# A change to a kernel

A Trainium2 kernel in raw Bass for eight cores. Each change is traced through the code before it is run; then its result is given, and at the end why.

## The inputs

From the reference program:

~~~python
D_MODEL = 1024
BATCH = 2
SEQ = 8192
DEPTH = 1
CHUNK = 64
MIX_WIDTH = D_MODEL
A_WIDTH = MIX_WIDTH // 2
B_WIDTH = MIX_WIDTH - A_WIDTH
GMLP_BLOCK = 128
A_HEADS = 4
A_HEAD_DIM = A_WIDTH // A_HEADS
CONV_WIDTH = 31
FFN_HIDDEN = ((8 * D_MODEL + 3 * 256 - 1) // (3 * 256)) * 256
IN_WIDTH = 2 * A_WIDTH + 2 * B_WIDTH
RMS_EPS = 1e-6
LN_EPS = 1e-5
def setup_inputs(seed: int = 0) -> dict:
    key = jax.random.key(seed)
    ks = jax.random.split(key, 20)
    f32 = jnp.float32
    d = D_MODEL
    inp = {}
    inp['x'] = jax.random.normal(ks[0], (BATCH, SEQ, d), f32)
    inp['norm1_g'] = 1.0 + 0.05 * jax.random.normal(ks[1], (d,), f32)
    inp['w_in'] = jax.random.normal(ks[2], (d, IN_WIDTH), f32) * d ** -0.5
    inp['gmlp_ln_g'] = 1.0 + 0.05 * jax.random.normal(ks[3], (A_WIDTH,), f32)
    inp['gmlp_ln_b'] = 0.02 * jax.random.normal(ks[4], (A_WIDTH,), f32)
    inp['gmlp_w_s'] = jax.random.normal(ks[5], (A_HEADS, GMLP_BLOCK, GMLP_BLOCK), f32) * GMLP_BLOCK ** -0.5
    inp['gmlp_b_s'] = 1.0 + 0.1 * jax.random.normal(ks[6], (A_HEADS, GMLP_BLOCK), f32)
    inp['conv_w'] = jax.random.normal(ks[7], (CONV_WIDTH, B_WIDTH), f32) * CONV_WIDTH ** -0.5
    inp['conv_b'] = 0.02 * jax.random.normal(ks[8], (B_WIDTH,), f32)
    inp['conv_ln_g'] = 1.0 + 0.05 * jax.random.normal(ks[9], (B_WIDTH,), f32)
    inp['conv_ln_b'] = 0.02 * jax.random.normal(ks[10], (B_WIDTH,), f32)
    inp['w_out'] = jax.random.normal(ks[11], (MIX_WIDTH, d), f32) * MIX_WIDTH ** -0.5
    inp['norm2_g'] = 1.0 + 0.05 * jax.random.normal(ks[12], (d,), f32)
    inp['w_gate'] = jax.random.normal(ks[13], (d, FFN_HIDDEN), f32) * d ** -0.5
    inp['w_up'] = jax.random.normal(ks[14], (d, FFN_HIDDEN), f32) * d ** -0.5
    inp['w_down'] = jax.random.normal(ks[15], (FFN_HIDDEN, d), f32) * FFN_HIDDEN ** -0.5
    inp['final_norm_g'] = 1.0 + 0.05 * jax.random.normal(ks[16], (d,), f32)
    return inp
~~~

## The kernel

This version passes the check below. Parts that the changes do not touch are left out, as marked.

~~~python
import numpy as np
from contextlib import ExitStack
import concourse.bass as bass
import concourse.mybir as mybir
from concourse.bass_utils import run_bass_kernel_spmd
F32 = mybir.dt.float32
BF16 = mybir.dt.bfloat16
AF = mybir.ActivationFunctionType
ALU = mybir.AluOpType
NCORES = 8
D = 1024
TOK = 2048
NT = TOK // 128
NG = 4
FH = 2816
PORTIONS = [5, 5, 4, 4, 4]
NP = len(PORTIONS)
OFFS = [sum(PORTIONS[:p]) for p in range(NP + 1)]
NPC = max(PORTIONS)
HEAD = 2
UNITS = [(p, g) for p in range(NP - 2) for g in range(NG)] + [(p, g) for p in (NP - 2, NP - 1) for g in range(NG - 1)]
UNITS += [(NP - 2, NG - 1), (NP - 1, NG - 1)]
NU = len(UNITS)
CHUNKS = [sum(PORTIONS[p] for p, _ in UNITS[:ui]) for ui in range(NU + 1)]
FINAL = 4 * (NU - 5)
LAST = [(NU - 2, c) for c in range(PORTIONS[NP - 2])] + [(NU - 1, c) for c in range(PORTIONS[NP - 1])]
HALO = 32
CW = 31
QUADS = 8
HSC = 540
RMS_EPS = 1e-6
LN_EPS = 1e-5
C_LG, C_LB, C_CB, C_GT, C_LNB, C_CWQ, C_ID, C_ID32 = 0, 4, 8, 12, 16, 20, 148, 276
C_END = 308
SEMS = (
    "d_cpk", "d_g1", "d_xh", "d_x0", "d_x1", "d_x2", "d_x3", "d_wb0", "d_wb1", "d_wb2", "d_wb3", "d_wv0", "d_wv1", "d_wu", "d_wst", "d_bs", "d_wout",
    "d_g2", "d_g3", "d_wa_0", "d_wa_1", "d_wb_0", "d_wb_1", "d_wm", "d_wd_0", "d_wd_1", "d_hsth", "d_hst0", "d_hst1", "d_hst2", "d_hst3", "d_hs0", "d_hs1",
    "d_T0", "d_T1", "d_y0", "d_y1", "d_y2", "d_y3", "d_yh",
    "a_warm", "a_bs", "a_sq1", "a_T", "a_gv", "a_gu", "a_th", "a_thh", "a_cT", "a_cn", "a_si", "a_sq2", "a_sl", "a_sq3", "a_lh", "a_std",
    "v_small", "v_grow", "v_cw", "v_wst", "v_ones", "v_bias", "v_xs", "v_glu", "v_gluh", "v_vst", "v_vn", "v_tmp", "v_ya", "v_cst",
    "v_res", "v_act", "v_acc", "v_lh", "v_eps", "v_r3", "v_out",
    "p_T", "p_g", "p_bs", "p_rs", "p_zh", "p_zb", "p_zv", "p_sp", "p_zu", "p_cv", "p_E1", "p_E2", "p_F", "p_gu", "p_dn", "p_lh",
    "g_half", "g_eps", "g_r1", "g_rv", "g_rc", "g_nc", "g_r2", "g_r3",
)
def build_program():
    nc = bass.Bass("TRN2", target_bir_lowering=False)
    def din(name, shape, dt=F32):
        return nc.dram_tensor(name, list(shape), dt, kind="ExternalInput").ap()
    x_d = din("x", [TOK, D])
    xh_d = din("xh", [HALO, D])
    win_d = din("w_in", [128, 4 * 4096])
    wout_d = din("w_out", [8, 128, D])
    wg_d = din("w_gate", [128, FH * 8])
    wu_d = din("w_up", [128, FH * 8])
    wd_d = din("w_down", [128, FH // 128 * D])
    rows_d = din("rows", [128, 3 * D])
    bsb_d = din("bsb", [128, 512])
    cpk_d = din("cpk", [128, C_END])
    wst_d = din("wst", [128, 512])
    y_d = nc.dram_tensor("y", [TOK, D], F32, kind="ExternalOutput").ap()
    h_d = nc.dram_tensor("h_scratch", [512, HALO + TOK], BF16, kind="Internal").ap()
# ... lines 62 to 66 left out
    ARENA_BYTES = 212000
    with ExitStack() as stack:
        arena = stack.enter_context(nc.sbuf_tensor("arena", [128, ARENA_BYTES // 2], BF16))
        psall = stack.enter_context(nc.psum_tensor("psall", [128, 4096], F32))
        s = {n: stack.enter_context(nc.semaphore(n)) for n in SEMS}
        top = [0]
        def place(off, shape, dt):
            n = int(np.prod(shape[1:]))
            ap = arena[:, off // 2:(off + n * (4 if dt == F32 else 2)) // 2]
            if dt == F32:
                ap = ap.bitcast(F32)
            if len(shape) == 3:
                ap = ap.rearrange("p (a b) -> p a b", a=shape[1])
            return ap
        def region(nbytes):
            off = top[0]
            top[0] = off + (nbytes + 63) // 64 * 64
            assert top[0] <= ARENA_BYTES, top[0]
            return off
        def sb(shape, dt):
            return place(region(int(np.prod(shape[1:])) * (4 if dt == F32 else 2)), shape, dt)
        def bank(i, n=512):
            return psall[:, i * 512:i * 512 + n]
        def bank16(i):
            return bank(i).bitcast(BF16)
        xres = sb([128, NT, D], F32)
        o_slot = [region(8192) for _ in range(2)]
        xsT = [place(o, [128, 8, 512], BF16) for o in o_slot]
        cT = [place(o, [128, 4, 512], F32) for o in o_slot]
        o_win = region(32768)
        win_f = place(o_win, [128, 4 * 4096], BF16)
        win_b = win_f[:, 0:8192].rearrange("p (k c n) -> p k c n", k=4, c=8)
        win_v = win_f[:, 8192:12288].rearrange("p (c n) -> p c n", c=8)
        win_u = win_f[:, 12288:16384].rearrange("p (c n) -> p c n", c=8)
        o_wout = region(16384)
        wout_f = place(o_wout, [128, 8 * D], BF16)
        wout = wout_f.rearrange("p (c n) -> p c n", c=8)
        hs = sb([128, 16, HSC], BF16)
        o_cw = region(8192)
        cw = place(o_cw, [128, 16 * QUADS, 32], BF16)
        cpk = sb([128, C_END], F32)
        identb = sb([128, 128], BF16)
# ... lines 109 to 112 left out
        o_xs = region(4096)
        xs = [place(o_xs + 2048 * i, [128, D], BF16) for i in range(2)]
        o_v = region(8192)
        vb = [place(o_v + 2048 * i, [128, 512], F32) for i in range(2)]
        vn = [place(o_v + 4096 + 1024 * j, [128, 512], BF16) for j in range(4)]
        o_u = region(10240)
        uT = [place(o_u + 2048 * i, [128, 512], F32) for i in range(2)]
        tmp = place(o_u + 4096, [128, 512], F32)
        hst = [place(o_u + 6144 + 1024 * i, [128, 512], BF16) for i in range(2)]
        sig = [sb([128, 512], F32) for _ in range(2)]
        junk = sb([128, D], BF16)
        o_out = region(16384)
        yaT = [place(o_out + 4096 * i, [128, 4, 512], BF16) for i in range(2)]
        cn = [place(o_out + 8192 + 1024 * j, [128, 512], BF16) for j in range(4)]
        yTb = place(o_out + 12288, [128, 4, 512], BF16)
        xh = place(o_v, [128, D], F32)
        xsTh = place(o_out + 12288, [128, 8, HALO], BF16)
        wstf = tmp.rearrange("p (h i) -> p h i", h=4)
        bsb = uT[0].rearrange("p (h i) -> p h i", h=4)
        ones = uT[1][:, 0:128]
        g1row = place(o_out, [128, D], F32)
        bsrow = place(o_out + 4096, [128, 512], F32)
        sigh = place(o_out + 8192, [128, 128], F32)
        hsth = place(o_out + 8704, [128, 128], BF16)
        hst2 = cn[2:4]
        hnT = [xsT[0], place(o_v, [128, 8, 512], BF16), xsT[1], place(o_cw, [128, 8, 512], BF16)]
        o_ffn = [o_win, o_wout]
        wgb = [place(o, [128, NPC * 1024], BF16) for o in o_ffn]
        wub = [place(o + NPC * 2048, [128, NPC * 1024], BF16) for o in o_ffn]
        wdb = [place(o + NPC * 4096, [128, NPC * D], BF16) for o in o_ffn]
        actT = [place(o_u + 5120 * i, [128, NPC, 512], BF16) for i in range(2)]
        sl = sig
        g3row = place(o_xs, [128, D], F32)
        ot = [place(o_out + 4096 * i, [128, D], F32) for i in range(4)]
        identf = cpk[:, C_ID:C_ID + 128]
        ss1, ss2, ss3 = stats[:, 0:17], stats[:, 17:33], stats[:, 33:49]
        r1, r2, r3 = stats[:, 49:66], stats[:, 66:82], stats[:, 82:98]
        mvv, mvc = stats[:, 98:130], stats[:, 130:162]
        rv, rc = stats[:, 162:178], stats[:, 178:194]
        bnv = [stats[:, 194 + 6 * i:200 + 6 * i] for i in range(2)]
        bnc = [stats[:, 206 + 6 * i:212 + 6 * i] for i in range(2)]
        eps = [stats[:, 218 + i:219 + i] for i in range(2)]
        nc_ = stats[:, 224:240]
        half = stats[:, 220:221]
        ss3h = stats[:, 221:222]
        ss3e = stats[:, 222:223]
        std = stats[:, 223:224]
        HALO_N = 4
        def tile_of(t):
            return t if t < 4 else t + 1
        def dma_T(n):
            return s[f"d_T{n % 2}"], 16 * ((n - HALO_N - 1) // 2 + 1)
        def glu_of(g, k):
            return 4 * g + k
        def staging(m):
            if m in (2, 3):
                return hst2[m - 2], s[f"d_hst{m}"], 16
            return hst[m % 2], s[f"d_hst{m % 2}"], 16 * ((m - 4) // 2 + 2 if m >= 4 else 1)
        def load_count(p):
            return p // 2 + 1
        ZB_BANKS = [(2, 3), (4, 5), (2, 3), (4, 5)]
        ZV_BANKS = [2, 3, 4, 5]
        E1_BANKS = [6, 7, 0, 1]
        E2_BANKS = [6, 6, 7, 7]
        SP_BANKS = [0, 1, 0, 1]
        ZU_BANKS = [2, 3, 2, 3]
        F_BANKS = [4, 6, 4, 6]
        F3_BANKS = [0, 6, 0, 6]
        PG_BANKS, PU_BANKS = [2, 3], [4, 5]
        PD_BANKS = [6, 0]
        def sync_program(sp):
            def load_x_first(t):
                sp.dma_start(out=xres[:, t, :], in_=x_v[:, t, :]).then_inc(s[f"d_x{t}"], 16)
# ... lines 186 to 193 left out
            sp.dma_start(out=wstf[:], in_=wst_d.rearrange("p (h i) -> p h i", h=4)).then_inc(s["d_wst"], 16)
            def load_x(t):
                sp.dma_start(out=xres[:, t, :], in_=x_v[:, t, :]).then_inc(s[f"d_x{t % 4}"], 16)
            def store_h(g, k):
                m = glu_of(g, k)
                lo = HALO + 512 * g
                sp.wait_ge(s["v_glu"], m + 1)
                buf, done, _ = staging(m)
                sp.dma_start(out=h_d[128 * k:128 * k + 128, lo:lo + 512], in_=buf).then_inc(done, 16)
            def load_hs(g, hf):
                for k in (2 * hf, 2 * hf + 1):
                    _, done, value = staging(glu_of(g, k))
                    sp.wait_ge(done, value)
                if g == 0:
                    sp.wait_ge(s["d_hsth"], 16)
                else:
                    sp.wait_ge(s["p_cv"], 4 * (g - 1) + 2 * hf + 2)
                for sh in range(4):
                    lo = 512 * g + HALO - 28 - sh
                    sp.dma_start(out=hs[32 * sh:32 * sh + 32, 8 * hf:8 * hf + 8, :],
                                 in_=h_v[:, 8 * hf:8 * hf + 8, lo:lo + HSC]).then_inc(s[f"d_hs{hf}"], 16)
            def transpose_tile(n):
                sp.wait_ge(s["v_xs"], n + 1)
                if n <= NT:
                    g, j = (n - 1) // 4, (n - 1) % 4
                    out = xsT[g % 2]
                    if g >= 2:
                        sp.wait_ge(s["p_E1"], 4 * (g - 1))
                else:
                    g, j = (n - 1 - NT) // 4, (n - 1) % 4
                    out = hnT[g]
                    if g != 1:
                        sp.wait_ge(s["p_E1"], {0: 12, 2: 16, 3: 16}[g])
                    else:
                        sp.wait_ge(s["p_sp"], 16)
                sp.dma_start_transpose(out=out[:, :, 128 * j:128 * j + 128], in_=xs[n % 2]).then_inc(s[f"d_T{n % 2}"], 16)
            sp.wait_ge(s["d_wb1"], 16)
            sp.wait_ge(s["a_sq1"], 4)
            for k in range(4):
                load_x(4 + k)
            store_h(0, 0)
            store_h(0, 1)
            sp.wait_ge(s["v_gluh"], 1)
            sp.dma_start(out=h_d[:, 0:HALO].rearrange("(k c) t -> c k t", c=128),
                         in_=hsth.rearrange("p (k t) -> p k t", k=4)).then_inc(s["d_hsth"], 16)
            store_h(0, 2)
            transpose_tile(tile_of(4))
            store_h(0, 3)
            transpose_tile(tile_of(5))
            transpose_tile(tile_of(6))
            transpose_tile(tile_of(7))
            load_hs(0, 0)
            load_hs(0, 1)
            for g in range(1, NG):
                if g == NG - 1:
                    sp.wait_ge(s["v_xs"], NT + 1)
                    sp.dma_start(out=grow[:], in_=rows_d[:, D:2 * D]).then_inc(s["d_g2"], 16)
                store_h(g, 0)
                if g == NG - 1:
                    transpose_tile(1 + NT)
                store_h(g, 1)
                if g < NG - 1:
                    for k in range(4):
                        sp.wait_ge(s["a_sq1"], tile_of(4 * g + k) + 1)
                        load_x(4 * g + 4 + k)
                load_hs(g, 0)
                store_h(g, 2)
                if g == NG - 1:
                    transpose_tile(1 + NT + 1)
                store_h(g, 3)
                if g == NG - 1:
                    transpose_tile(1 + NT + 2)
                transpose_tile(1 + NT + 3 if g == NG - 1 else tile_of(4 * g + 4))
                load_hs(g, 1)
                if g < NG - 1:
                    for j in range(1, 4):
                        transpose_tile(tile_of(4 * g + 4 + j))
            for t in range(4, NT):
                transpose_tile(1 + NT + t)
            for n in range(2 * NT - 1, 2 * NT + 1):
                sp.wait_ge(*dma_T(n))
            sp.dma_start(out=g3row[:], in_=rows_d[:, 2 * D:3 * D]).then_inc(s["d_g3"], 16)
            for t in range(NT - 1):
                sp.wait_ge(s["v_out"], t + 1)
                sp.dma_start(out=y_v[:, t, :], in_=ot[t % 4][:]).then_inc(s[f"d_y{t % 4}"], 16)
            sp.wait_ge(s["v_out"], NT)
            sp.dma_start(out=y_v[:, NT - 1, 0:512], in_=ot[3][:, 0:512]).then_inc(s["d_y3"], 16)
            for i in range(4):
                sp.wait_ge(s[f"d_y{i}"], 16 * (NT // 4))
            sp.wait_ge(s["d_yh"], 16)
        def pool_program(gp):
            n_eps = [0]
            def rsqrt(out, var, e, done, npart=128):
                i = n_eps[0] % 2
                gp.tensor_scalar(out=eps[i][0:npart, :], in0=var, scalar1=e, scalar2=1.0, op0=ALU.add,
                                 op1=ALU.mult).then_inc(s["g_eps"], 1)
                n_eps[0] += 1
                gp.wait_ge(s["g_eps"], n_eps[0])
                gp.tensor_tensor(out=out, in0=eps[i][0:npart, :], in1=half[0:npart, :], op=ALU.pow).then_inc(s[done], 1)
            def x_rsqrt(n):
                npart = HALO if n == HALO_N else 128
                gp.wait_ge(s["a_sq1"], n + 1)
                rsqrt(r1[0:npart, n:n + 1], ss1[0:npart, n:n + 1], RMS_EPS, "g_r1", npart)
            def v_rsqrt(t):
                gp.wait_ge(s["v_vst"], t + 1)
                rsqrt(rv[:, t:t + 1], mvv[:, 2 * t + 1:2 * t + 2], LN_EPS, "g_rv")
            def c_rsqrt(t):
                gp.wait_ge(s["v_cst"], t + 1)
                rsqrt(rc[:, t:t + 1], mvc[:, 2 * t + 1:2 * t + 2], LN_EPS, "g_rc")
                gp.wait_ge(s["g_rc"], t + 1)
                gp.tensor_scalar(out=nc_[:, t:t + 1], in0=mvc[:, 2 * t:2 * t + 1], scalar1=rc[:, t:t + 1], scalar2=-1.0,
                                 op0=ALU.mult, op1=ALU.mult).then_inc(s["g_nc"], 1)
            def h_rsqrt(t):
                gp.wait_ge(s["a_sq2"], t + 1)
                rsqrt(r2[:, t:t + 1], ss2[:, t:t + 1], RMS_EPS, "g_r2")
            def y_rsqrt(t):
                gp.wait_ge(s["a_sq3"], t + 1)
                rsqrt(r3[:, t:t + 1], ss3[:, t:t + 1], RMS_EPS, "g_r3")
            def load_gate_up(p):
# ... lines 313 to 318 left out
                for lo, hi, done in parts:
                    if p == 0 and lo == HEAD:
                        gp.wait_ge(s["d_hs1"], 64 * NG)
                    lo, hi = 1024 * lo, 1024 * hi
                    gp.dma_start(out=wgb[b][:, lo:hi], in_=wg_d[:, f0 + lo:f0 + hi]).then_inc(s[done], 16)
                    gp.dma_start(out=wub[b][:, lo:hi], in_=wu_d[:, f0 + lo:f0 + hi]).then_inc(s[done], 16)
            def load_down(p):
                b, n, f0 = p % 2, PORTIONS[p], OFFS[p] * 1024
                if p >= 2:
                    gp.wait_ge(s["p_dn"], 4 * NG * (p - 1))
                gp.dma_start(out=wdb[b][:, 0:1024 * n], in_=wd_d[:, f0:f0 + 1024 * n]).then_inc(s[f"d_wd_{b}"], 16)
            def load_win(lo, hi, done):
                gp.dma_start(out=win_f[:, lo:hi], in_=win_d[:, lo:hi]).then_inc(s[done], 16)
# ... lines 332 to 346 left out
            for i in range(NG):
# ... lines 348 to 356 left out
                if i + 1 < NG:
                    for j in range(4):
                        x_rsqrt(1 + 4 * (i + 1) + j)
                else:
                    gp.wait_ge(s["p_zu"], 4 * NG)
                    load_gate_up(0)
# ... lines 363 to 378 left out
        def tensor_program(pe):
            held = {}
            def wait_bank(*banks):
                for b in banks:
                    if b in held:
                        pe.wait_ge(*held[b])
            def transposes(n, b, npart=128):
                wait_bank(b)
                pe.wait_ge(s["v_xs"], n + 1)
                for dc in range(8):
                    ins = pe.transpose(out=bank16(b)[:, dc * 128:dc * 128 + npart],
                                       in_=xs[n % 2][0:npart, dc * 128:(dc + 1) * 128],
                                       identity=identb[0:npart, 0:npart])
                ins.then_inc(s["p_T"], 1)
                held[b] = (s["a_T"], n + 1)
            def z_b(g, k):
                m = glu_of(g, k)
                pe.wait_ge(s[f"d_wb{k}"], 16)
                bg, ba = ZB_BANKS[k]
                for b, c0 in ((bg, 128), (ba, 0)):
                    wait_bank(b)
                    for dc in range(8):
                        ins = pe.matmul(bank(b), lhsT=win_b[:, k, dc, c0:c0 + 128], rhs=xsT[g % 2][:, dc, :],
                                        start=(dc == 0), stop=(dc == 7))
                    ins.then_inc(s["p_zb"], 1)
                    held[b] = (s["v_glu"], m + 1)
            def z_halo():
                wait_bank(6, 7)
                pe.wait_ge(s["a_T"], HALO_N + 1)
                for k in range(4):
                    pe.wait_ge(s[f"d_wb{k}"], 16)
                    for b, c0 in ((6, 128), (7, 0)):
                        for dc in range(8):
                            ins = pe.matmul(bank(b)[:, HALO * k:HALO * k + HALO], lhsT=win_b[:, k, dc, c0:c0 + 128],
                                            rhs=xsTh[:, dc, :], start=(dc == 0), stop=(dc == 7))
                ins.then_inc(s["p_zh"], 1)
                held[6] = held[7] = (s["v_gluh"], 1)
            def z_v(g, j):
                t, b = 4 * g + j, ZV_BANKS[j]
                wait_bank(b)
                pe.wait_ge(*dma_T(tile_of(t)))
                for dc in range(8):
                    ins = pe.matmul(bank(b), lhsT=xsT[g % 2][:, dc, 128 * j:128 * j + 128], rhs=win_v[:, dc, :],
                                    start=(dc == 0), stop=(dc == 7))
                ins.then_inc(s["p_zv"], 1)
                held[b] = (s["a_gv"], t + 1)
            def spatial(g, h):
                b = SP_BANKS[h]
                wait_bank(b)
                pe.wait_ge(s["v_wst"], 2)
                for j in range(4):
                    pe.wait_ge(s["v_vn"], 4 * g + j + 1)
                    ins = pe.matmul(bank(b)[:, 128 * j:128 * j + 128], lhsT=vn[j][:, 128 * h:128 * h + 128],
                                    rhs=wsT[:, h, :], start=True, stop=True)
                ins.then_inc(s["p_sp"], 1)
                held[b] = (s["v_tmp"], 4 * g + h + 1)
            def z_u(g, h):
                b = ZU_BANKS[h]
                wait_bank(b)
                pe.wait_ge(s["d_wu"], 16)
                for dc in range(8):
                    ins = pe.matmul(bank(b), lhsT=win_u[:, dc, 128 * h:128 * h + 128], rhs=xsT[g % 2][:, dc, :],
                                    start=(dc == 0), stop=(dc == 7))
                ins.then_inc(s["p_zu"], 1)
                held[b] = (s["a_gu"], 4 * g + h + 1)
            def conv(g, k):
                b = k % 2
                wait_bank(b)
                pe.wait_ge(s["v_cw"], 1)
                pe.wait_ge(s[f"d_hs{k // 2}"], 64 * (g + 1))
                for q in range(QUADS):
                    for j in range(4):
                        ins = pe.matmul(bank(b)[32 * j:32 * j + 32, :], lhsT=cw[:, (4 * k + j) * QUADS + q, :],
                                        rhs=hs[:, 4 * k + j, 28 - 4 * q:28 - 4 * q + 512],
                                        start=(q == 0), stop=(q == QUADS - 1), tile_position=(0, 32 * j))
                ins.then_inc(s["p_cv"], 1)
                held[b] = (s["a_cT"], 4 * g + k + 1)
# ... lines 456 to 468 left out
            def stage_E2(g):
                wait_bank(*E2_BANKS)
                for j in range(4):
                    pe.wait_ge(s["a_cn"], 4 * g + j + 1)
                    for k in range(4):
                        b, lo = E2_BANKS[k], 512 * (k % 2)
                        ins = pe.transpose(out=bank16(b)[:, lo + 128 * j:lo + 128 * j + 128],
                                           in_=cn[j][:, 128 * k:128 * k + 128], identity=identb[:])
                        if j == 3:
                            ins.then_inc(s["p_E2"], 1)
                            held[b] = (s["a_si"], 4 * g + k + 1)
# ... lines 480 to 493 left out
            def gate_up(ui, c):
# ... lines 495 to 498 left out
                else:
                    pe.wait_ge(s[f"d_wa_{b}" if c < HEAD else f"d_wb_{b}"], 32 * load_count(p))
                if c == 0:
                    for j in range(4):
# ... lines 503 to 510 left out
            def down(ui, j):
                p, g = UNITS[ui]
                n, bk = PORTIONS[p], PD_BANKS[j % 2]
                wait_bank(bk, bk + 1)
                pe.wait_ge(s[f"d_wd_{p % 2}"], 16 * load_count(p))
                pe.wait_ge(s["v_act"], CHUNKS[ui + 1])
                for hf in range(2):
                    for c in range(n):
                        ins = pe.matmul(bank(bk + hf), lhsT=actT[ui % 2][:, c, 128 * j:128 * j + 128],
                                        rhs=wdb[p % 2][:, 1024 * c + 512 * hf:1024 * c + 512 * hf + 512], start=(c == 0), stop=(c == n - 1))
                ins.then_inc(s["p_dn"], 1)
                held[bk] = held[bk + 1] = (s["v_acc"], 4 * ui + j + 1)
# ... lines 523 to 544 left out
            def keep_warm(n):
                for _ in range(n):
                    pe.matmul(bank(7), lhsT=identb, rhs=identb.unsqueeze(1).broadcast_to([128, 4, 128]), start=True, stop=True)
            pe.wait_ge(s["v_small"], 1)
            def z_v_half(j, hf):
                b = ZV_BANKS[j]
                pe.wait_ge(s[f"d_wv{hf}"], 16)
                if hf == 0:
                    wait_bank(b)
                    pe.wait_ge(s["a_T"], j + 1)
                for dc in range(4 * hf, 4 * hf + 4):
                    ins = pe.matmul(bank(b), lhsT=xsT[0][:, dc, 128 * j:128 * j + 128], rhs=win_v[:, dc, :],
                                    start=(dc == 0), stop=(dc == 7))
                if hf == 1:
                    ins.then_inc(s["p_zv"], 1)
                    held[b] = (s["a_gv"], j + 1)
# ... lines 561 to 580 left out
            for i in range(NG):
                g = i - 1
                if i == 0:
                    for k in range(4):
# ... lines 585 to 591 left out
                        z_b(0, k)
                else:
                    for j in range(4):
                        z_v(i, j)
# ... lines 596 to 625 left out
            for ui in range(2, NU):
                for c in range(PORTIONS[UNITS[ui][0]]):
                    gate_up(ui, c)
                    if c < 4 and ui < NU - 1:
                        down(ui - 1, c)
            for j in range(4):
                down_last(j)
        def scalar_program(act):
            last_square = []
            def square(src, npart, out, done, count):
                if last_square:
                    act.wait_ge(*last_square[-1])
                act.activation(out=junk[0:npart, 0:src.shape[1]], in_=src, func=AF.Square, scale=1.0 / 32.0,
                               accum_out=out).then_inc(s[done], 1)
                last_square.append((s[done], count))
            def x_square(t):
                act.wait_ge(s[f"d_x{t % 4}"], 16 * (t // 4 + 1))
                n = tile_of(t)
                square(xres[:, t, :], 128, ss1[:, n:n + 1], "a_sq1", n + 1)
            def h_square(t):
                act.wait_ge(s["v_res"], t + 1)
                square(xres[:, t, :], 128, ss2[:, t:t + 1], "a_sq2", t + 1)
            def y_square(t):
                if t < NT - 1:
                    act.wait_ge(s["v_acc"], FINAL + t + 1)
                    square(xres[:, t, :], 128, ss3[:, t:t + 1], "a_sq3", t + 1)
                else:
                    act.wait_ge(s["v_lh"], 1)
                    square(xres[:, t, 0:512], 128, ss3[:, t:t + 1], "a_sq3", t + 1)
                    act.wait_ge(s["v_acc"], FINAL + t + 1)
                    square(xres[:, t, 512:1024], 128, ss3h, "a_lh", 1)
            def evacuate(n, b, npart=128):
                act.wait_ge(s["p_T"], n + 1)
                if n == HALO_N:
                    out = xsTh[:]
                else:
                    out = xsT[0][:, :, 128 * n:128 * n + 128]
                act.copy(out=out, in_=bank16(b).rearrange("p (c t) -> p c t", c=8)[:, :, 0:npart]).then_inc(s["a_T"], 1)
            def gelu_v(t):
                act.wait_ge(s["p_zv"], t + 1)
                if t >= 2:
                    act.wait_ge(s["v_vn"], t - 1)
                else:
                    act.wait_ge(s["v_xs"], HALO_N + 1)
                act.activation(out=vb[t % 2], in_=bank(ZV_BANKS[t % 4]), func=AF.Gelu_apprx_tanh).then_inc(s["a_gv"], 1)
            def gelu_u(g, h):
                act.wait_ge(s["p_zu"], 4 * g + h + 1)
                if 4 * g + h >= 2:
                    act.wait_ge(s["v_ya"], 4 * g + h - 1)
                else:
                    act.wait_ge(s["v_bias"], 1)
                act.activation(out=uT[h % 2], in_=bank(ZU_BANKS[h]), func=AF.Gelu_apprx_tanh).then_inc(s["a_gu"], 1)
            def tanh(m, b):
                act.wait_ge(s["p_zb"], 2 * m + 1)
                if m >= 2:
                    act.wait_ge(s["v_glu"], m - 1)
                act.activation(out=sig[m % 2], in_=bank(b), func=AF.Tanh, scale=0.5).then_inc(s["a_th"], 1)
            def evacuate_conv(g, k):
                act.wait_ge(s["p_cv"], 4 * g + k + 1)
                act.activation(out=cT[g % 2][:, k, :], in_=bank(k % 2), func=AF.Identity,
                               bias=cpk[:, C_CB + k:C_CB + k + 1], scale=1.0).then_inc(s["a_cT"], 1)
            def c_normal(t):
                g, j = t // 4, t % 4
                act.wait_ge(s["g_nc"], t + 1)
                if g >= 1:
                    act.wait_ge(s["p_E2"], 4 * g)
                elif j >= 2:
                    act.wait_ge(s[f"d_hst{j}"], 16)
                else:
                    act.wait_ge(s["d_hsth"], 16)
                act.activation(out=cn[j], in_=bank(E1_BANKS[j]), func=AF.Identity, scale=rc[:, t:t + 1],
                               bias=nc_[:, t:t + 1]).then_inc(s["a_cn"], 1)
            def silu_conv(g, k):
                lo = 512 * (k % 2)
                act.wait_ge(s["p_E2"], 4 * g + 2 * (k // 2) + 2)
                if g >= 1:
                    act.wait_ge(s["p_F"], 4 * g)
                act.activation(out=yTb[:, k, :], in_=bank16(E2_BANKS[k])[:, lo:lo + 512], func=AF.Silu,
                               scale=cpk[:, C_LG + k:C_LG + k + 1], bias=cpk[:, C_LB + k:C_LB + k + 1]).then_inc(s["a_si"], 1)
            def silu(ui, c):
                m = CHUNKS[ui] + c
                act.wait_ge(s["p_gu"], 2 * m + 1)
                if m >= 2:
                    act.wait_ge(s["v_act"], m - 1)
                act.activation(out=sl[m % 2], in_=bank(PG_BANKS[m % 2]), func=AF.Silu).then_inc(s["a_sl"], 1)
            act.wait_ge(s["v_ones"], 1)
            act.activation(out=junk[:, 0:128], in_=ones, func=AF.Square, scale=1.0 / 32.0).then_inc(s["a_warm"], 1)
            last_square.append((s["a_warm"], 1))
            x_square(0)
            x_square(1)
            evacuate(0, 0)
            x_square(2)
            evacuate(1, 1)
            act.wait_ge(s["p_bs"], 1)
            act.copy(out=bsb, in_=bank(6).rearrange("p (h i) -> p h i", h=4)).then_inc(s["a_bs"], 1)
            x_square(3)
            evacuate(2, 0)
            act.wait_ge(s["d_xh"], 16)
            square(xh[0:HALO, :], HALO, ss1[0:HALO, HALO_N:HALO_N + 1], "a_sq1", HALO_N + 1)
            evacuate(3, 1)
            evacuate(HALO_N, 0, HALO)
            act.wait_ge(s["d_cpk"], 16)
            for i in range(NG):
                g = i - 1
                for j in range(4):
                    gelu_v(4 * i + j)
                if i == 0:
                    for k in range(4):
                        if k == 3:
                            act.wait_ge(s["p_zh"], 1)
                            act.activation(out=sigh, in_=bank(6, 128), func=AF.Tanh, scale=0.5).then_inc(s["a_thh"], 1)
                        tanh(glu_of(0, k), ZB_BANKS[k][0])
                    x_square(4)
                    x_square(5)
                else:
                    tanh(glu_of(i, 0), ZB_BANKS[0][0])
                    for k in range(4):
                        evacuate_conv(g, k)
                    c_normal(4 * g)
                    tanh(glu_of(i, 1), ZB_BANKS[1][0])
                    c_normal(4 * g + 1)
                    c_normal(4 * g + 2)
                    c_normal(4 * g + 3)
                    tanh(glu_of(i, 2), ZB_BANKS[2][0])
                    for k in range(4):
                        silu_conv(g, k)
                    tanh(glu_of(i, 3), ZB_BANKS[3][0])
                for h in range(4):
                    gelu_u(i, h)
                    if i == 0 and h == 0:
                        x_square(6)
                        x_square(7)
                    if 1 <= i < NG - 1:
                        x_square(4 * (i + 1) + h)
                if i >= 1:
                    for j in range(4):
                        h_square(4 * g + j)
            g = NG - 1
            silu(0, 0)
            silu(0, 1)
            for k in range(4):
                evacuate_conv(g, k)
            silu(0, 2)
            for j in range(4):
                c_normal(4 * g + j)
            silu(0, 3)
            silu(0, 4)
            for k in range(4):
                silu_conv(g, k)
            silu(1, 0)
            for j in range(4):
                h_square(4 * g + j)
            for c in range(1, PORTIONS[0]):
                silu(1, c)
            for ui in range(2, NU):
                for c in range(PORTIONS[UNITS[ui][0]]):
                    silu(ui, c)
                    if c < 4 and NU - 5 <= ui - 1 < NU - 2:
                        y_square(4 * (ui - 1 - NU + 5) + c)
            for j in range(4):
                if j == 2:
                    act.wait_ge(s["a_sq3"], 1)
                    act.activation(out=std, in_=ss3[:, 0:1], func=AF.Sqrt, scale=1.0).then_inc(s["a_std"], 1)
                y_square(NT - 4 + j)
            act.wait_ge(s["a_lh"], 1)
            act.wait_ge(s["v_eps"], 1)
            act.wait_ge(s["a_std"], 1)
            act.activation(out=std, in_=ss3h, func=AF.Sqrt, scale=1.0, bias=ss3e).then_inc(s["a_std"], 1)
            act.wait_ge(s["v_out"], NT + 1)
            act.dma_start(out=y_v[:, NT - 1, 512:1024], in_=ot[3][:, 512:1024]).then_inc(s["d_yh"], 16)
        def vector_program(dve):
            small = [0]
            def step(ins):
                small[0] += 1
                ins.then_inc(s["v_small"], 1)
            def after_small():
                dve.wait_ge(s["v_small"], small[0])
            def scale_xs(n, src, rr, npart=128, row=grow):
                if n - 2 > HALO_N:
                    dve.wait_ge(*dma_T(n - 2))
                elif n >= 2:
                    dve.wait_ge(s["p_T"], n - 1)
                dve.scalar_tensor_tensor(out=xs[n % 2][0:npart, :], in0=src, scalar=rr, in1=row[0:npart, :], op0=ALU.mult,
                                         op1=ALU.mult).then_inc(s["v_xs"], 1)
            def xs_tile(t):
                n = tile_of(t)
                dve.wait_ge(s["g_r1"], n + 1)
                scale_xs(n, xres[:, t, :], r1[:, n:n + 1], row=bank(4, 1024) if t == 0 else grow)
            def hn_tile(t):
                dve.wait_ge(s["g_r2"], t + 1)
                dve.wait_ge(s["d_g2"], 16)
                scale_xs(1 + NT + t, xres[:, t, :], r2[:, t:t + 1])
            def glu(m, b):
                dve.wait_ge(s["a_th"], m + 1)
                dve.wait_ge(s["p_zb"], 2 * m + 2)
                if m >= 4:
                    _, done, value = staging(m)
                    dve.wait_ge(done, value - 16)
                dve.scalar_tensor_tensor(out=staging(m)[0], in0=sig[m % 2], scalar=1.0, in1=bank(b), op0=ALU.add,
                                         op1=ALU.mult).then_inc(s["v_glu"], 1)
            def v_stats(t):
                dve.wait_ge(s["a_gv"], t + 1)
                step(dve.bn_stats(out=bnv[t % 2], in_=vb[t % 2]))
                after_small()
                dve.bn_aggr(out=mvv[:, 2 * t:2 * t + 2], in_=bnv[t % 2]).then_inc(s["v_vst"], 1)
            def v_normal(t):
                g, j = t // 4, t % 4
                dve.wait_ge(s["g_rv"], t + 1)
                if g >= 1:
                    dve.wait_ge(s["p_sp"], 4 * g)
                dve.tensor_scalar(out=vn[j], in0=vb[t % 2], scalar1=mvv[:, 2 * t:2 * t + 1], scalar2=rv[:, t:t + 1],
                                  op0=ALU.subtract, op1=ALU.mult).then_inc(s["v_vn"], 1)
            def gate_u(g, h):
                n = 4 * g + h
                if n >= 1:
                    dve.wait_ge(s["v_ya"], n)
                else:
                    dve.wait_ge(s["v_bias"], 1)
                dve.wait_ge(s["p_sp"], n + 1)
                dve.scalar_tensor_tensor(
                    out=tmp.rearrange("p (j i) -> p j i", j=4), in0=bank(SP_BANKS[h]).rearrange("p (j i) -> p j i", j=4),
                    scalar=cpk[:, C_GT + h:C_GT + h + 1], in1=biasT[:, h:h + 1, :].broadcast_to([128, 4, 128]),
                    op0=ALU.mult, op1=ALU.add).then_inc(s["v_tmp"], 1)
                dve.wait_ge(s["v_tmp"], n + 1)
                dve.wait_ge(s["a_gu"], n + 1)
                if g >= 2:
                    dve.wait_ge(s["p_F"], 4 * (g - 1))
                dve.tensor_tensor(out=yaT[g % 2][:, h, :], in0=tmp, in1=uT[h % 2], op=ALU.mult).then_inc(s["v_ya"], 1)
            def c_stats(t):
                b = E1_BANKS[t % 4]
                dve.wait_ge(s["p_E1"], t + 1)
                step(dve.bn_stats(out=bnc[t % 2], in_=bank(b)))
                after_small()
                dve.bn_aggr(out=mvc[:, 2 * t:2 * t + 2], in_=bnc[t % 2]).then_inc(s["v_cst"], 1)
            def residual(t):
                b = (F3_BANKS if t >= NT - 4 else F_BANKS)[t % 4]
                dve.wait_ge(s["p_F"], t + 1)
                dve.tensor_tensor(out=xres[:, t, :], in0=xres[:, t, :], in1=bank(b, 1024), op=ALU.add).then_inc(s["v_res"], 1)
            def multiply(ui, c):
                m = CHUNKS[ui] + c
                dve.wait_ge(s["a_sl"], m + 1)
                dve.wait_ge(s["p_gu"], 2 * m + 2)
                if ui >= 2:
                    dve.wait_ge(s["p_dn"], 4 * (ui - 1))
                dve.tensor_tensor(out=actT[ui % 2][:, c, :], in0=sl[m % 2], in1=bank(PU_BANKS[m % 2]),
                                  op=ALU.mult).then_inc(s["v_act"], 1)
            def accumulate(ui, j):
                t = 4 * UNITS[ui][1] + j
                dve.wait_ge(s["p_dn"], 4 * ui + j + 1)
                dve.tensor_tensor(out=xres[:, t, :], in0=xres[:, t, :], in1=bank(PD_BANKS[j % 2], 1024),
                                  op=ALU.add).then_inc(s["v_acc"], 1)
            def accumulate_last(j):
                t, bk = NT - 4 + j, PD_BANKS[j % 2]
                if j == 3:
# ... lines 880 to 883 left out
                    dve.tensor_tensor(out=xres[:, t, 512:1024], in0=xres[:, t, 512:1024], in1=bank(bk + 1),
                                      op=ALU.add).then_inc(s["v_acc"], 1)
                else:
                    dve.wait_ge(s["p_dn"], 4 * (NU - 2) + j + 1)
                    dve.tensor_tensor(out=xres[:, t, :], in0=xres[:, t, :], in1=bank(bk, 1024), op=ALU.add).then_inc(
                        s["v_acc"], 1)
            def output_last():
                t = NT - 1
                dve.wait_ge(s["a_sq3"], NT)
                dve.tensor_scalar(out=ss3e, in0=ss3[:, t:t + 1], scalar1=RMS_EPS, scalar2=1.0, op0=ALU.add,
                                  op1=ALU.mult).then_inc(s["v_eps"], 1)
                output(NT - 2)
                dve.wait_ge(s["a_std"], 2)
# ... lines 897 to 899 left out
                dve.wait_ge(s["v_acc"], FINAL + NT)
                dve.wait_ge(s["d_y3"], 16 * (t // 4))
                for lo in (0, 512):
                    dve.scalar_tensor_tensor(out=ot[3][:, lo:lo + 512], in0=xres[:, t, lo:lo + 512], scalar=r3[:, t:t + 1],
                                             in1=g3row[:, lo:lo + 512], op0=ALU.mult, op1=ALU.mult).then_inc(s["v_out"], 1)
            def output(t):
                dve.wait_ge(s["g_r3"], t + 1)
                if t == 0:
                    dve.wait_ge(s["d_g3"], 16)
                if t >= 4:
                    dve.wait_ge(s[f"d_y{t % 4}"], 16 * (t // 4))
                dve.scalar_tensor_tensor(out=ot[t % 4], in0=xres[:, t, :], scalar=r3[:, t:t + 1], in1=g3row[:],
                                         op0=ALU.mult, op1=ALU.mult).then_inc(s["v_out"], 1)
            dve.memset(ones, 1.0).then_inc(s["v_ones"], 1)
            dve.wait_ge(s["d_cpk"], 16)
            step(dve.tensor_copy(out=identb[:], in_=identf))
            dve.wait_ge(s["p_g"], 1)
            xs_tile(0)
            dve.tensor_copy(out=grow[:], in_=bank(4, 1024)).then_inc(s["v_grow"], 1)
            dve.wait_ge(s["v_grow"], 1)
            xs_tile(1)
            xs_tile(2)
            xs_tile(3)
            dve.wait_ge(s["g_r1"], HALO_N + 1)
            scale_xs(HALO_N, xh[0:HALO, :], r1[0:HALO, HALO_N:HALO_N + 1], HALO)
            for i in range(NG):
                g = i - 1
# ... lines 927 to 934 left out
                if i == 0:
                    glu(glu_of(0, 0), ZB_BANKS[0][1])
                    id_b = cpk[:, C_ID32:C_ID32 + 32].unsqueeze(1).broadcast_to([128, 16 * QUADS, 32])
                    cw_b = cpk[:, C_CWQ:C_CWQ + 16 * QUADS].unsqueeze(2).broadcast_to([128, 16 * QUADS, 32])
                    dve.scalar_tensor_tensor(out=cw[:], in0=cw_b, scalar=0.5, in1=id_b, op0=ALU.mult, op1=ALU.mult).then_inc(
                        s["v_cw"], 1)
                    glu(glu_of(0, 1), ZB_BANKS[1][1])
                    dve.wait_ge(s["d_wst"], 16)
                    dve.memset(wstf[64:128, :, 0:64], 0.0).then_inc(s["v_wst"], 1)
                    dve.wait_ge(s["v_wst"], 1)
                    dve.tensor_copy(out=wsT[:], in_=wstf).then_inc(s["v_wst"], 1)
                    glu(glu_of(0, 2), ZB_BANKS[2][1])
                    dve.wait_ge(s["a_thh"], 1)
                    dve.wait_ge(s["p_zh"], 1)
                    dve.scalar_tensor_tensor(out=hsth, in0=sigh, scalar=1.0, in1=bank(7, 128), op0=ALU.add,
                                             op1=ALU.mult).then_inc(s["v_gluh"], 1)
                    dve.wait_ge(s["v_wst"], 2)
                    dve.wait_ge(s["p_rs"], 1)
                    dve.wait_ge(s["a_bs"], 1)
                    for h in range(4):
                        ins = dve.scalar_tensor_tensor(out=biasT[:, h, :], in0=bank(7)[:, 128 * h:128 * h + 128],
                                                       scalar=cpk[:, C_LNB + h:C_LNB + h + 1], in1=bsb[:, h, :],
                                                       op0=ALU.mult, op1=ALU.add)
                    ins.then_inc(s["v_bias"], 1)
                    glu(glu_of(0, 3), ZB_BANKS[3][1])
                    xs_tile(4)
                else:
                    if i + 1 == NG:
                        hn_tile(0)
                    glu(glu_of(i, 0), ZB_BANKS[0][1])
                    for j in range(4):
                        c_stats(4 * g + j)
                    for k in range(1, 4):
                        glu(glu_of(i, k), ZB_BANKS[k][1])
                        if i + 1 == NG and k >= 2:
                            hn_tile(k - 1)
                for h in range(4):
                    gate_u(i, h)
                    if i == 0 and h == 0:
                        xs_tile(5)
                    elif i == 0 and h == 1:
                        xs_tile(6)
                        xs_tile(7)
                    elif h % 2 == 1 and 1 <= i < NG - 1:
                        xs_tile(4 * (i + 1) + h // 2)
                    elif h == 1 and i == NG - 1:
                        hn_tile(3)
                if i >= 1:
                    for j in range(4):
                        residual(4 * g + j)
                        if j >= 2 and i + 1 < NG:
                            xs_tile(4 * (i + 1) + j)
                        elif j < 2 and i + 1 == NG:
                            hn_tile(4 + j)
            g = NG - 1
            multiply(0, 0)
            hn_tile(6)
            multiply(0, 1)
            hn_tile(7)
            multiply(0, 2)
            for j in range(4):
                c_stats(4 * g + j)
            multiply(0, 3)
            hn_tile(8)
# ... lines 999 to 1011 left out
            for ui in range(2, NU):
                for c in range(PORTIONS[UNITS[ui][0]]):
                    multiply(ui, c)
                    if c < 4 and ui < NU - 1:
                        accumulate(ui - 1, c)
                        t = 4 * (ui - 1 - NU + 5) + c
                        if t >= 1:
                            output(t - 1)
                    if ui == NU - 1 and c == 0:
                        output(NT - 5)
            for j in range(4):
                accumulate_last(j)
                if j == 3:
                    output_last()
                elif j >= 1:
                    output(NT - 5 + j)
        with nc.Block() as block:
# ... lines 1029 to 1032 left out
            block.sync(sync_program)
    return nc
_NC_CACHE = {}
def _get_nc():
    if "nc" not in _NC_CACHE:
        _NC_CACHE["nc"] = build_program()
    return _NC_CACHE["nc"]
def kernel(x, norm1_g, w_in, gmlp_ln_g, gmlp_ln_b, gmlp_w_s, gmlp_b_s, conv_w, conv_b,
           conv_ln_g, conv_ln_b, w_out, norm2_g, w_gate, w_up, w_down, final_norm_g):
    f = lambda a: np.ascontiguousarray(np.asarray(a, dtype=np.float32))
    x = f(x)
    B, SEQ, _ = x.shape
    xf = x.reshape(B * SEQ, D)
    cores_per_batch = NCORES // B
    def row(v):
        return np.broadcast_to(f(v).reshape(1, -1), (128, f(v).size))
    def cols(v):
        return f(v).reshape(4, 128).T
    rows = np.ascontiguousarray(np.concatenate([row(norm1_g), row(norm2_g), row(final_norm_g)], axis=1))
    taps = np.zeros((32, 512), np.float32)
    taps[0:CW] = f(conv_w)[::-1]
# ... lines 1054 to 1062 left out
    cpk[:, C_ID32:C_ID32 + 32] = np.tile(np.eye(32, dtype=np.float32), (4, 1))
    wst = np.ascontiguousarray(f(gmlp_w_s).transpose(2, 0, 1).reshape(128, 512))
    bsb = np.ascontiguousarray(row(gmlp_b_s))
    def by_rows(w, width):
        w = f(w).reshape(-1, 128, w.shape[1] // width, width)
        return np.ascontiguousarray(w.transpose(1, 2, 0, 3)).reshape(128, -1)
    wi = f(w_in)
    glu = [wi[:, c:c + 128] for k in range(4) for c in (1024 + 128 * k, 1536 + 128 * k)]
# ... lines 1071 to 1076 left out
    for c in range(NCORES):
        r0 = c * TOK
        if c % cores_per_batch == 0:
            xh = np.zeros((HALO, D), np.float32)
        else:
            xh = np.ascontiguousarray(xf[r0 - HALO:r0])
        m = dict(shared)
# ... lines 1084 to 1088 left out
    out = np.concatenate([np.asarray(r["y"], dtype=np.float32) for r in res.results], axis=0)
    return out.reshape(B, SEQ, D)
~~~

## The check

Each version is built for the chip and then run in the instruction-level simulator with its race detector on. The run must end, and the outputs must be finite and agree with the reference within bounds. A version can fail by a data race, a semaphore race, a deadlock, NaN or inf, wrong values, a read of memory that it has not written, or a refusal by the build. The simulator fills memory that was never written with NaN and refuses most reads of bytes that still belong to an earlier tile. The race detector takes semaphore waits and drains, with what follows from them, as order. Queue order serves between TensorE's matmuls and transposes, except in the row-tile case below; on another engine it does not order a compute instruction's write after an earlier compute instruction's read, whatever the distance. It also counts as data races, when nothing orders them, two engines on one PSUM bank and 32-partition quadrant, reads included; two matmuls from different row tiles of one tiling mode into one bank and quadrant; and two Pool instructions in which different Q7 cores both read or both write the same 16 partitions, the cores being counted from each operand's start partition. A wait on an engine's compute instruction covers its earlier compute instructions. Most reads of SBUF or PSUM bytes last written under another tensor's name are refused, padding included.

## Change 1, to the kernel above

~~~diff
--- before.py
+++ after.py
@@ -35,7 +35,7 @@
 SEMS = (
     "d_cpk", "d_g1", "d_xh", "d_x0", "d_x1", "d_x2", "d_x3", "d_wb0", "d_wb1", "d_wb2", "d_wb3", "d_wv0", "d_wv1", "d_wu", "d_wst", "d_bs", "d_wout",
     "d_g2", "d_g3", "d_wa_0", "d_wa_1", "d_wb_0", "d_wb_1", "d_wm", "d_wd_0", "d_wd_1", "d_hsth", "d_hst0", "d_hst1", "d_hst2", "d_hst3", "d_hs0", "d_hs1",
-    "d_T0", "d_T1", "d_y0", "d_y1", "d_y2", "d_y3", "d_yh",
+    "d_T0", "d_T1", "d_T6", "d_T7", "d_y0", "d_y1", "d_y2", "d_y3", "d_yh",
     "a_warm", "a_bs", "a_sq1", "a_T", "a_gv", "a_gu", "a_th", "a_thh", "a_cT", "a_cn", "a_si", "a_sq2", "a_sl", "a_sq3", "a_lh", "a_std",
     "v_small", "v_grow", "v_cw", "v_wst", "v_ones", "v_bias", "v_xs", "v_glu", "v_gluh", "v_vst", "v_vn", "v_tmp", "v_ya", "v_cst",
     "v_res", "v_act", "v_acc", "v_lh", "v_eps", "v_r3", "v_out",
@@ -132,6 +132,7 @@
         ones = uT[1][:, 0:128]
         g1row = place(o_out, [128, D], F32)
         bsrow = place(o_out + 4096, [128, 512], F32)
+        xs67 = [place(o_out + 4096 + 2048 * i, [128, D], BF16) for i in range(2)]
         sigh = place(o_out + 8192, [128, 128], F32)
         hsth = place(o_out + 8704, [128, 128], BF16)
         hst2 = cn[2:4]
@@ -160,8 +161,12 @@
         HALO_N = 4
         def tile_of(t):
             return t if t < 4 else t + 1
+        def scaled(n):
+            return xs67[n - tile_of(6)] if n in (tile_of(6), tile_of(7)) else xs[n % 2]
         def dma_T(n):
-            return s[f"d_T{n % 2}"], 16 * ((n - HALO_N - 1) // 2 + 1)
+            if n in (tile_of(6), tile_of(7)):
+                return s[f"d_T{n - 1}"], 16
+            return s[f"d_T{n % 2}"], 16 * ((n - HALO_N - 1) // 2 + (1 if n < tile_of(6) else 0))
         def glu_of(g, k):
             return 4 * g + k
         def staging(m):
@@ -226,7 +231,7 @@
                         sp.wait_ge(s["p_E1"], {0: 12, 2: 16, 3: 16}[g])
                     else:
                         sp.wait_ge(s["p_sp"], 16)
-                sp.dma_start_transpose(out=out[:, :, 128 * j:128 * j + 128], in_=xs[n % 2]).then_inc(s[f"d_T{n % 2}"], 16)
+                sp.dma_start_transpose(out=out[:, :, 128 * j:128 * j + 128], in_=scaled(n)).then_inc(dma_T(n)[0], 16)
             sp.wait_ge(s["d_wb1"], 16)
             sp.wait_ge(s["a_sq1"], 4)
             for k in range(4):
@@ -241,9 +246,12 @@
             store_h(0, 3)
             transpose_tile(tile_of(5))
             transpose_tile(tile_of(6))
+            load_hs(0, 0)
             transpose_tile(tile_of(7))
-            load_hs(0, 0)
             load_hs(0, 1)
+            for k in range(4):
+                sp.wait_ge(s["a_sq1"], tile_of(4 + k) + 1)
+                load_x(8 + k)
             for g in range(1, NG):
                 if g == NG - 1:
                     sp.wait_ge(s["v_xs"], NT + 1)
@@ -252,7 +260,7 @@
                 if g == NG - 1:
                     transpose_tile(1 + NT)
                 store_h(g, 1)
-                if g < NG - 1:
+                if g == 2:
                     for k in range(4):
                         sp.wait_ge(s["a_sq1"], tile_of(4 * g + k) + 1)
                         load_x(4 * g + 4 + k)
@@ -735,8 +743,9 @@
                             act.wait_ge(s["p_zh"], 1)
                             act.activation(out=sigh, in_=bank(6, 128), func=AF.Tanh, scale=0.5).then_inc(s["a_thh"], 1)
                         tanh(glu_of(0, k), ZB_BANKS[k][0])
-                    x_square(4)
-                    x_square(5)
+                        if k >= 2:
+                            x_square(2 * k)
+                            x_square(2 * k + 1)
                 else:
                     tanh(glu_of(i, 0), ZB_BANKS[0][0])
                     for k in range(4):
@@ -752,9 +761,6 @@
                     tanh(glu_of(i, 3), ZB_BANKS[3][0])
                 for h in range(4):
                     gelu_u(i, h)
-                    if i == 0 and h == 0:
-                        x_square(6)
-                        x_square(7)
                     if 1 <= i < NG - 1:
                         x_square(4 * (i + 1) + h)
                 if i >= 1:
@@ -801,11 +807,11 @@
             def after_small():
                 dve.wait_ge(s["v_small"], small[0])
             def scale_xs(n, src, rr, npart=128, row=grow):
-                if n - 2 > HALO_N:
-                    dve.wait_ge(*dma_T(n - 2))
-                elif n >= 2:
+                if n - 2 > HALO_N + 2:
+                    dve.wait_ge(*dma_T(n - 4 if n - 2 <= tile_of(7) else n - 2))
+                elif 2 <= n <= HALO_N + 2:
                     dve.wait_ge(s["p_T"], n - 1)
-                dve.scalar_tensor_tensor(out=xs[n % 2][0:npart, :], in0=src, scalar=rr, in1=row[0:npart, :], op0=ALU.mult,
+                dve.scalar_tensor_tensor(out=scaled(n)[0:npart, :], in0=src, scalar=rr, in1=row[0:npart, :], op0=ALU.mult,
                                          op1=ALU.mult).then_inc(s["v_xs"], 1)
             def xs_tile(t):
                 n = tile_of(t)
@@ -956,8 +962,9 @@
                                                        scalar=cpk[:, C_LNB + h:C_LNB + h + 1], in1=bsb[:, h, :],
                                                        op0=ALU.mult, op1=ALU.add)
                     ins.then_inc(s["v_bias"], 1)
+                    xs_tile(4)
                     glu(glu_of(0, 3), ZB_BANKS[3][1])
-                    xs_tile(4)
+                    xs_tile(5)
                 else:
                     if i + 1 == NG:
                         hn_tile(0)
@@ -970,11 +977,8 @@
                             hn_tile(k - 1)
                 for h in range(4):
                     gate_u(i, h)
-                    if i == 0 and h == 0:
-                        xs_tile(5)
-                    elif i == 0 and h == 1:
-                        xs_tile(6)
-                        xs_tile(7)
+                    if i == 0 and h < 2:
+                        xs_tile(6 + h)
                     elif h % 2 == 1 and 1 <= i < NG - 1:
                         xs_tile(4 * (i + 1) + h // 2)
                     elif h == 1 and i == NG - 1:
~~~

### Trace

1. The hunks, in order.
- `SEMS` gains `d_T6`, `d_T7`.
- `xs67` is placed at `o_out + 4096` and `o_out + 6144`, 2048 bytes each.
- `scaled(n)` sends n = 7, 8 to `xs67`; `dma_T` gives them their own semaphores and lowers later counts.
- `transpose_tile` reads `scaled(n)` and increments `dma_T(n)[0]`.
- SP: `load_hs(0, 0)` goes ahead of `transpose_tile(tile_of(7))`; loads of x tiles 8 to 11 move before the `g` loop; the in-loop load remains for g == 2.
- ACT: `x_square(4..7)` move into the `tanh` loop at k = 2 and 3.
- DVE: `scale_xs` waits and output change; `xs_tile(4)` precedes `glu(0,3)`, `xs_tile(5)` follows it, 6 and 7 follow `gate_u(0,0)` and `gate_u(0,1)`.

2. Semaphore numbers. `tile_of(6)` = 7 and `tile_of(7)` = 8, so n = 7 maps to `d_T6` and n = 8 to `d_T7`, both listed, value 16. The list stays below the 256 semaphores on the core, of which some are reserved.
For the rest: n = 5 gives `d_T1` at 16*(0+1) = 16; n = 6 gives `d_T0` at 16*(0+1) = 16. n = 9: (9-5)//2 = 2, so `d_T1` at 32, which is its second increment. n = 10: 5//2 = 2, `d_T0` at 32. n = 11: 48. The last ones, n = 31 and 32: 13, so 208 on each; `d_T1` is incremented by 5, 9, 11, ..., 31, which is 1 + 12 = 13 DMAs. The count agrees.

3. Can two DMAs in flight fill one count? The page on DMA warns that a shared semaphore can reach a value by mixing completions. n = 9 is transposed after `v_xs` reaches 10, and `scale_xs(9)` has n - 2 = 7 > 6 and 7 <= 8, so it waits `dma_T(5)`, the full 16 of `d_T1`. `scale_xs(10)` likewise waits `dma_T(6)`. `scale_xs(11)` waits `dma_T(9)`. Each semaphore therefore has one DMA in flight. PE's wait for `d_T1` at 16 in `z_v(1, 0)` precedes n = 9 also: `xs_tile(8)` follows `gate_u(1, 1)`, which needs `p_sp` of group 1, which needs `z_v(1, j)`.

4. WAR on `xs`. n = 5 writes `xs[1]`, last read by the PE transpose of n = 3: `2 <= n <= 6` waits `p_T` 4. n = 6 writes `xs[0]` after `p_T` 5, the halo transpose. n = 9 and 10 overwrite the tiles of n = 5 and 6, whose DMAs step 3 covers. n = 7 and 8 take no wait in `scale_xs`; their safety depends on who else owns the `xs67` bytes.

5. Who owns `o_out + 4096` to `o_out + 8192`? `yaT[1]`, `bsrow` (first 2048 bytes) and `ot[1]`. `g1row` ends at `o_out + 4096`; `sigh` starts at 8192 and `hsth` follows it. So no live halo bytes are hit.
Is `bsrow` finished when `xs_tile(6)` writes `xs67[0]`? The matmul reading it lies in left-out lines, but ACT copies bank 6 to `bsb` after `p_bs` and increments `a_bs`; DVE waits `a_bs` and `p_rs` before `biasT`, both before `xs_tile(6)`. As far as the printed lines tell, that orders it.

6. Can `yaT[1]` be overwritten while a transpose still reads `xs67`? Its first write is `gate_u(1, 0)`, behind `p_sp` >= 5. `spatial(1, 0)` waits `v_vn` to 8; `v_normal(7)` rests on `g_rv`, `v_vst`, `a_gv`, `p_zv` 8; `z_v(1, 2)` waits `d_T6` and `z_v(1, 3)` waits `d_T7`. Both DMAs have completed in full. `gate_u(0, h)` writes `yaT[0]`, the 4096 bytes below. `ot[1]` comes much later. Closed, and the write order on DVE follows from the same chain.

7. ACT. At k = 2: `tanh(2)`, then `x_square(4)` and `(5)` wait `d_x0`, `d_x1` at 32. SP issues `load_x(4..7)` after `d_wb1` and `a_sq1` 4, before any `store_h`, so no wait runs back to `tanh(3)`. At k = 3: the halo tanh, `tanh(3)`, then squares 6 and 7. `junk` is guarded by `last_square`, whose counts stay consecutive: 5, then 6, 7, 8, 9.

8. Does moving `xs_tile(4)` ahead of `glu(0,3)` make a cycle? It needs `g_r1` 6, from Pool's `x_rsqrt(5)`, from `a_sq1` 6, which ACT gives before `tanh(3)`. Pool lines before it in i = 0 are left out; the natural inputs, `v_vst` 1 to 4, come at the top of the DVE loop, also left out. ACT at `tanh(3)` needs `v_glu` 2 and `p_zb` 7; `z_b(0, 3)` takes banks 4 and 5, freed by `glu(0,1)`. None waits on `glu(0,3)`. `xs_tile(5)` needs `a_sq1` 7, also earlier; tiles 6 and 7 need squares placed before `gelu_u`. No cycle appears.

9. SP. `load_hs(0, 0)` waits `d_hst0`, `d_hst1` at 16 and `d_hsth`; all four `store_h(0, k)` and the halo store are already issued. It reads columns 4 - sh up to 544 of rows for k = 0, 1, all written by those stores. SP next waits `v_xs` 9 for n = 8; DVE reaches `xs_tile(7)` after `gate_u(0,1)`, whose inputs do not use the `hs` loads. `load_hs(0, 1)` follows.
The early loads wait `a_sq1` 6 to 9, already implied by the transposes, then put `d_x0..3` on 48. `x_square(4+k)` has passed 32 by then, so no mixing. `x_square(8+h)` in i = 1 waits 48. At g == 2 the loads cover tiles 12 to 15, after squares 8 to 11. Every tile 0 to 15 is loaded once.

10. DMA transposes. All are issued from SP, one stream, so the Trainium skill's DMA page has no concurrent-stream fault here; BF16, 128 partitions, and 64-byte-aligned `o_out` keep the new source legal. Destinations for n = 7 and 8 are the same columns of `xsT[1]`. Space is unchanged because `xs67` lies over an existing region.

11. Weighing. The riskiest access is `xs67` laid over `bsrow` and `yaT[1]` with no wait in `scale_xs`; `dve.wait_ge(s["a_bs"], 1)` and the `dma_T` wait in `z_v(1, j)` close it. The renumbered counts agree and the moved loads keep their waits. What remains is the left-out Pool and PE code of i = 0. The forecast is a pass.

Verdict before the run: it passes the check (chance of passing: 88 in 100).

### Result

The version passed the check. It also gave the right result on a Trainium2 chip.

## Why change 1 passed

A near version failed with a semaphore race:

~~~text
SemaphoreRace: PE (I-404) waits for semaphore $134 d_T1 >= 16, which can be met by SP (I-7137) (incremented it to 16) and also by SP (I-7143) (incremented it to 32): on hardware the wait may pass after either.
~~~

From that version to this one:

~~~diff
--- before.py
+++ after.py
@@ -36,5 +36,5 @@
     "d_cpk", "d_g1", "d_xh", "d_x0", "d_x1", "d_x2", "d_x3", "d_wb0", "d_wb1", "d_wb2", "d_wb3", "d_wv0", "d_wv1", "d_wu", "d_wst", "d_bs", "d_wout",
     "d_g2", "d_g3", "d_wa_0", "d_wa_1", "d_wb_0", "d_wb_1", "d_wm", "d_wd_0", "d_wd_1", "d_hsth", "d_hst0", "d_hst1", "d_hst2", "d_hst3", "d_hs0", "d_hs1",
-    "d_T0", "d_T1", "d_y0", "d_y1", "d_y2", "d_y3", "d_yh",
+    "d_T0", "d_T1", "d_T6", "d_T7", "d_y0", "d_y1", "d_y2", "d_y3", "d_yh",
     "a_warm", "a_bs", "a_sq1", "a_T", "a_gv", "a_gu", "a_th", "a_thh", "a_cT", "a_cn", "a_si", "a_sq2", "a_sl", "a_sq3", "a_lh", "a_std",
     "v_small", "v_grow", "v_cw", "v_wst", "v_ones", "v_bias", "v_xs", "v_glu", "v_gluh", "v_vst", "v_vn", "v_tmp", "v_ya", "v_cst",
@@ -165,5 +165,7 @@
             return xs67[n - tile_of(6)] if n in (tile_of(6), tile_of(7)) else xs[n % 2]
         def dma_T(n):
-            return s[f"d_T{n % 2}"], 16 * ((n - HALO_N - 1) // 2 + 1)
+            if n in (tile_of(6), tile_of(7)):
+                return s[f"d_T{n - 1}"], 16
+            return s[f"d_T{n % 2}"], 16 * ((n - HALO_N - 1) // 2 + (1 if n < tile_of(6) else 0))
         def glu_of(g, k):
             return 4 * g + k
@@ -230,5 +232,5 @@
                     else:
                         sp.wait_ge(s["p_sp"], 16)
-                sp.dma_start_transpose(out=out[:, :, 128 * j:128 * j + 128], in_=scaled(n)).then_inc(s[f"d_T{n % 2}"], 16)
+                sp.dma_start_transpose(out=out[:, :, 128 * j:128 * j + 128], in_=scaled(n)).then_inc(dma_T(n)[0], 16)
             sp.wait_ge(s["d_wb1"], 16)
             sp.wait_ge(s["a_sq1"], 4)
@@ -807,5 +809,5 @@
             def scale_xs(n, src, rr, npart=128, row=grow):
                 if n - 2 > HALO_N + 2:
-                    dve.wait_ge(*dma_T(n - 2))
+                    dve.wait_ge(*dma_T(n - 4 if n - 2 <= tile_of(7) else n - 2))
                 elif 2 <= n <= HALO_N + 2:
                     dve.wait_ge(s["p_T"], n - 1)
~~~

The riskiest spot is the counting of the transposes. Tiles n = 7 and 8 are scaled into `xs67`, so `scale_xs` takes no wait for them, and their DMAs may be in flight beside those of n = 5 and 6.

In the near version n = 5 and n = 7 both increment `d_T1`. `transpose_tile` for n = 7 waits only `v_xs` 8 (its `p_sp` and `p_E1` waits lie elsewhere), and n - 2 = 5 fails `n - 2 > HALO_N + 2`. Nothing orders their completions. The message shows it: `d_T1 >= 16` can be met by I-7137 or I-7143. In the near version `dma_T` gives 16 on `d_T1` only for n = 5 and 32 only for n = 7, so these are the DMAs of n = 5 and n = 7, and I-404 is the wait in `z_v(1, 0)`. In the kernel before the change, `dve.wait_ge(*dma_T(n - 2))` held n = 7 back until n = 5 had landed.

Here `return s[f"d_T{n - 1}"], 16` gives 7 and 8 their own semaphores. The next `d_T1` increment is n = 9. `scale_xs(9)` waits `dma_T(5)`, and `xs_tile(8)` follows `gate_u(1, 1)`, whose `p_sp` wait rests on `z_v(1, 0)`.

The deciding rule is in the message and in the Trainium skill's DMA page: DMAs in flight together need separate semaphores when a wait counts only some of them.

The trace in hindsight. Step 3 decided it: it asked whether two DMAs can fill one count, and placed both the DMA wait and PE's wait ahead of n = 9, which is what the near version lacked between n = 5 and n = 7. It did not spell out that the separate semaphores for 7 and 8 are the cure. Step 2's counts recount: 13 increments, 208, on `d_T0` and `d_T1`. Step 5 rested on the left-out matmul reading `bsrow`, and step 8 on left-out Pool and DVE lines; the pass settles both for the checker, and the chip run gave the right result.

To carry over. When a change gives some tiles new buffers and so drops the wait that spaced out their DMAs, check, for every wait that counts only some of the DMAs on one semaphore, that each increment it does not count is ordered after the wait or after the increments it counts.
